# A change to a kernel

A Trainium2 kernel in raw Bass. Each change is traced through the code before it is run; then its result is given, and at the end why.

## The inputs

From the reference program:

~~~python
D_MODEL = 1024
BATCH = 1
SEQ = 256
DEPTH = 1
GRID_W = 64
CTX_LEN = 256
N_MIXERS = 2
N_HEADS = 16
HEAD_DIM = D_MODEL // N_HEADS
NA_MAX_ROWS = 8
NA_COLS = 16
POOL_SIZES = (2, 4, 8, 16)
N_POOL_GROUPS = len(POOL_SIZES)
POOL_GROUP_DIM = D_MODEL // N_POOL_GROUPS
N_EXPERTS = 32
TOP_K = 4
D_EXPERT = D_MODEL
SWIGLU_LIMIT = 7.0
SWIGLU_ALPHA = 1.702
RMS_EPS = 1e-6
N_ATTN_LAYERS = (DEPTH + N_MIXERS - 1) // N_MIXERS
N_POOL_LAYERS = DEPTH // N_MIXERS
kernel_name = 'hybrid_natten_pool_moe_dit'
_drawn_inputs = setup_inputs
def setup_inputs(seed: int = 0) -> dict:
    key = jax.random.key(seed)
    ks = jax.random.split(key, 20)
    f32 = jnp.float32
    D = D_MODEL
    nrm = lambda k, shape, s: jax.random.normal(k, shape, f32) * s
    return {
        'x': nrm(ks[0], (BATCH, SEQ, D), 1.0),
        'c': nrm(ks[1], (BATCH, D), 1.0),
        'ctx': nrm(ks[2], (BATCH, CTX_LEN, D), 1.0),
        'c_ctx': nrm(ks[3], (D,), 1.0),
        'ada_w': nrm(ks[4], (DEPTH, D, 6 * D), 0.5 * D ** -0.5),
        'ada_b': nrm(ks[5], (DEPTH, 6 * D), 0.02),
        'norm_g': 1.0 + nrm(ks[6], (DEPTH, 4, D), 0.05),
        'na_w_qkv': nrm(ks[7], (N_ATTN_LAYERS, D, 3 * D), D ** -0.5),
        'na_w_o': nrm(ks[8], (N_ATTN_LAYERS, D, D), D ** -0.5),
        'na_rpb': nrm(ks[9], (N_ATTN_LAYERS, N_HEADS, 2 * NA_MAX_ROWS - 1, 2 * NA_COLS - 1), 0.1),
        'pool_w': nrm(ks[10], (N_POOL_LAYERS, N_POOL_GROUPS, POOL_GROUP_DIM, POOL_GROUP_DIM), POOL_GROUP_DIM ** -0.5),
        'pool_b': nrm(ks[11], (N_POOL_LAYERS, N_POOL_GROUPS, POOL_GROUP_DIM), 0.02),
        'pool_scale': 1.0 + nrm(ks[12], (N_POOL_LAYERS, D), 0.1),
        'moe_w_router': nrm(ks[13], (DEPTH, D, N_EXPERTS), D ** -0.5),
        'moe_b_router': nrm(ks[14], (DEPTH, N_EXPERTS), 0.01),
        'moe_w_up': nrm(ks[15], (DEPTH, N_EXPERTS, D, 2 * D_EXPERT), D ** -0.5),
        'moe_b_up': nrm(ks[16], (DEPTH, N_EXPERTS, 2 * D_EXPERT), 0.02),
        'moe_w_down': nrm(ks[17], (DEPTH, N_EXPERTS, D_EXPERT, D), D_EXPERT ** -0.5),
        'moe_b_down': nrm(ks[18], (DEPTH, N_EXPERTS, D), 0.02),
    }
def setup_inputs(seed=0):
    import zlib
    import numpy as np
    out = dict(_drawn_inputs(seed))
    spreads = {}
    factors = {'na_rpb': 4.332, 'moe_b_up': 8.0, 'moe_b_down': 8.0, 'moe_b_router': 2.778}
    for name, (base, spread) in spreads.items():
        noise = np.random.default_rng([zlib.crc32(name.encode()), seed]).standard_normal(out[name].shape)
        drawn = base * np.exp(spread * noise) if base else spread * noise
        out[name] = __import__('jax').numpy.asarray(drawn.astype(out[name].dtype))
    for name, factor in factors.items():
        out[name] = (out[name] * factor).astype(out[name].dtype)
    return out
~~~

## The kernel

This version passes the check below. Parts that the changes do not touch are left out, as marked.

~~~python
from contextlib import ExitStack
import concourse.bass as bass
import numpy as np
from concourse import mybir
from concourse.alu_op_type import AluOpType as ALU
F32 = mybir.dt.float32
F32R = mybir.dt.float32r
BF16 = mybir.dt.bfloat16
I32 = mybir.dt.int32
ACT = mybir.ActivationFunctionType
AX = mybir.AxisListType
P = 128
D = 1024
TOK = 256
CTX = 256
KC = D // P
HEADS, HD = 16, 64
GRID_W, ROWS, WIN = 64, 4, 16
RPB_ROWS, RPB_COLS = 15, 31
E, TOPK = 32, 4
SLOTS = 64
MAX_EXTRA = (TOK * TOPK) // SLOTS - 1
NCOL = E + MAX_EXTRA + 1
EPS = 1e-6
NEG = -1.0e30
NOT_A_LOGIT = -3.0e38
LIMIT, ALPHA = 7.0, 1.702
HALF = 512
RING = 12
ADA0, QK, VV, ADA1, ADA2, WO, EXP = 0, 8, 16, 20, 28, 36, 40
PER, UPS = 6, 4
BIAS_SLOTS, BIAS_ROWS = 10, 6
def build(nc, x, c, ctx_in, c_ctx, ada_w, ada_b, norm_g, w_qkv, w_o, rpb, w_router, b_router,
          w_up, b_up, w_down, b_down, out):
    with ExitStack() as st:
        def sb(name, shape, dt=F32):
            return st.enter_context(nc.sbuf_tensor(name, shape, dt))
        def also(name, shape):
            with nc.sbuf_tensor(name, shape, F32R) as tensor:
                return tensor
        def sem(name):
            return st.enter_context(nc.semaphore(name))
        pair = [st.enter_context(nc.psum_tensor(f"pair{i}", [P, 2, HALF], F32)) for i in range(4)]
        bank = [pair[i // 2][:, i % 2, :] for i in range(8)]
        ring_low = also("ring_low", [P, RING, 2048])
        ring = sb("ring", [P, RING, 2048])
        tokens = sb("tokens", [P, 4, D])
        bias = tokens[:, :, :].rearrange("p a d -> p (a d)")[:, 0:BIAS_SLOTS * BIAS_ROWS * GRID_W].rearrange(
            "p (b c) -> p b c", c=BIAS_ROWS * GRID_W)
        hT_low_mem = also("hT_low", [P, KC * 512])
        hT_low = hT_low_mem[:, :].rearrange("p (k t) -> p k t", k=KC)
        hT_mem = sb("hT_mem", [P, KC * 512])
        hT = hT_mem[:, :].rearrange("p (k t) -> p k t", k=KC)
        oT = hT_mem[:, 0:2048].rearrange("p (k t) -> p k t", k=KC)
        acc = hT_mem[:, 2048:4096].rearrange("p (t d) -> p t d", t=2)
        kT_mem = sb("kT_mem", [P, KC * 512])
        kT = kT_mem[:, :].rearrange("p (k t) -> p k t", k=KC)
        x1 = kT_mem[:, 0:2048].rearrange("p (t d) -> p t d", t=2)
        x1T = kT_mem[:, 2048:4096].rearrange("p (k t) -> p k t", k=KC)
        q_mem = sb("q_mem", [P, KC * TOK])
        qT = q_mem[:, :].rearrange("p (k t) -> p k t", k=KC)
        h2 = q_mem[:, :].rearrange("p (t d) -> p t d", t=2)
# ... lines 63 to 81 left out
        mod_high, mod = [], []
# ... lines 83 to 91 left out
        adab = sb("adab", [P, 3, HALF])
# ... lines 93 to 103 left out
        ident = sb("ident", [P, P])
        ones = sb("ones", [P, P])
        before = sb("before", [P, P])
        sel = sb("sel", [P, 2, P])
        pmod = sb("pmod", [P, 1])
# ... lines 109 to 124 left out
        rinv = sb("rinv", [P, 2, 2])
        wr = sb("wr", [P, KC, E])
        br = sb("br", [P, E])
        bup = tokens[0:E, 0:2, :].rearrange("p a d -> p (a d)")
        xe = hT_mem[:, 0:HALF]
        bup_parts = tokens[:, 2, :].bitcast(BF16)[0:3 * E, :]
        bup_part = hT_mem[0:E, 2048:3072].bitcast(BF16)
        bdown = tokens[0:E, 3, :]
        rank_e, gate_e2 = small[:, 6:8, :], small[:, 4:6, :]
        rT, blocks, first = mod[1][0:E, 0:TOK], mod[1][0:E, 256:260], mod[1][0:E, 260:261]
        owner, base, place, inside = (mod[1][0:E, a:a + NCOL] for a in (320, 384, 448, 512))
        owner3 = mod[1][0:3 * E, 576:576 + NCOL]
        bsel = mod[1][0:3 * E, 640:640 + SLOTS // 2].bitcast(BF16)
        gate_slot = sb("gate_slot", [P, 1])
        rank_col = sb("rank_col", [P, 2, NCOL])
        gate_col = sb("gate_col", [P, 2, NCOL])
        block_no = sb("block_no", [E, NCOL])
        whose_i = sb("whose_i", [1, NCOL], I32)
        ends_i = sb("ends_i", [1, E], I32)
        slot_in = [sem(f"slot_in{i}") for i in range(RING)]
        expert_in = [sem(f"expert_in{j}") for j in range(PER)]
        ring_free = sem("ring_free")
# ... lines 147 to 156 left out
        dve_step = sem("dve_step")
        adab_zero = sem("adab_zero")
        c_sig, c_silu, c_T, cond_ready = sem("c_sig"), sem("c_silu"), sem("c_T"), sem("cond_ready")
        rows_ready, bc_done = sem("rows_ready"), sem("bc_done")
# ... lines 161 to 164 left out
        bias_ready, bias_used = sem("bias_ready"), sem("bias_used")
        s_done, max_ready, exp_ready = sem("s_done"), sem("max_ready"), sem("exp_ready")
# ... lines 167 to 176 left out
        counts_done, blocks_ready, first_done = sem("counts_done"), sem("blocks_ready"), sem("first_done")
        owner_ready, rT_done, rT_ready, tables_done = sem("owner_ready"), sem("rT_done"), sem("rT_ready"), sem("tables_done")
        tables_ready, rank_ready, bsel_ready, bup_split = sem("tables_ready"), sem("rank_ready"), sem("bsel_ready"), sem("bup_split")
# ... lines 180 to 183 left out
        sig_ready, pre_ready, act_ready = sem("sig_ready"), sem("pre_ready"), sem("act_ready")
        aT_low, aT_high, aT_dve, aT_act = sem("aT_low"), sem("aT_high"), sem("aT_dve"), sem("aT_act")
        y_ready, y_split, slot_gates = sem("y_ready"), sem("y_split"), sem("slot_gates")
        part_done, acc_done = sem("part_done"), sem("acc_done")
        gated, fin_ready = sem("gated"), sem("fin_ready")
        def chunk_here(eng, n):
            eng.wait_ge(slot_in[n % RING], 16 * (n // RING + 1))
        def expert_chunk_here(eng, e, j):
            eng.wait_ge(expert_in[j], e * 16 + 16)
        def expert_chunk(j):
            s = (EXP + 2 * j) % RING
            return ring[:, s:s + 2, :].rearrange("p s n -> p (s n)")
        def proj_here(eng, i):
            if i % 8 == 7:
                eng.wait_ge(split_used, i + 1)
            else:
                eng.wait_ge(proj_done, i + 1 - i // 8)
        def step_columns(s):
            what, k = s // KC, s % KC
            if what < 2:
                return (QK + k) % RING, slice(D * what, D * what + D)
            return (VV + k // 2) % RING, slice(D * (k % 2), D * (k % 2) + D)
        def token_rows(src):
            return src[0].rearrange("(t p) d -> p t d", p=P)
        def by_row(t):
            return t.rearrange("p (r c) -> p r c", c=GRID_W)
        def backwards(t):
            return by_row(t)[:, :, ::-1]
        def wchunk(n):
            return ring[:, n % RING, :]
        def wpair(n, i):
            return ring[:, (n + i // 2) % RING, D * (i % 2):D * (i % 2) + D]
        def load_bias(eng, h):
            s = h % BIAS_SLOTS
            for half in range(2):
# ... lines 219 to 221 left out
                eng.dma_start(dst.rearrange("p (i c) -> p i c", i=BIAS_ROWS), src).then_inc(in_bias[s], 16)
        def number_of_blocks(eng):
            eng.wait_ge(tables_ready, 1)
            return eng.value_load(ends_i[0:1, E - 1:E], min_val=E, max_val=E + MAX_EXTRA)
        LAST_BANKS = ((6, 7), (0, 1))
        TR_BANK = [2 + i % 6 for i in range(8)]
        BC1 = [(0, 0), (0, 1), (0, 2), (0, 3)]
        DUOS = HEADS
        MASK_AT = [5 + i for i in range(HEADS - BIAS_SLOTS)]
        BC_AT = [1, 3, 5, 7]
# ... lines 232 to 234 left out
        def _(sp):
# ... lines 236 to 274 left out
                load(n)
            up_2k = w_up[0].rearrange("e (j p k) n -> e j p (k n)", p=P, k=2)
            down_4k = w_down[0].rearrange("e (j p k) n -> e j p (k n)", p=P, k=4)
            def load_expert(e, j):
                src = (up_2k[bass.ds(e, 1), j] if j < UPS else down_4k[bass.ds(e, 1), j - UPS])
                sp.dma_start(expert_chunk(j), src.rearrange("a p n -> (a p) n")).then_inc(expert_in[j], 16)
            def expert(e, blocks_before):
                for j in range(PER):
                    sp.wait_ge(ring_free, blocks_before * PER + (EXP - PER + j + 1))
                    load_expert(e, j)
            for j in range(PER):
                sp.wait_ge(ring_free, EXP - RING + 2 * j + 2)
                load_expert(0, j)
            sp.wait_ge(tables_ready, 1)
            with sp.Fori(1, E) as e:
                blocks_before = sp.value_load(ends_i[0:1, bass.ds(e - 1, 1)], min_val=1, max_val=E + MAX_EXTRA)
                expert(e, blocks_before)
            for t in range(2):
                for i in range(2):
                    h = slice(HALF * i, HALF * i + HALF)
# ... lines 295 to 382 left out
        def _(sc):
# ... lines 384 to 464 left out
            def take_part_logit(t):
                sc.wait_ge(part_logit_done, t + 1)
                s.activation(part_logit[:, t, :], bank[4 + 2 * t][:, 0:P], ACT.Copy).then_inc(part_logit_ready, 1)
            sc.wait_ge(s_done, DUOS)
            sc.dma_start(x1, token_rows(x)).then_inc(in_res, 16)
            sc.wait_ge(bias_used, DUOS)
            sc.dma_start(bup, b_up[0]).then_inc(in_bup, 16)
            sc.dma_start(bdown, b_down[0]).then_inc(in_bdown, 16)
            for t in range(2):
                if t == 1:
# ... lines 475 to 497 left out
            def take_xT(b):
                sc.wait_ge(xeT_done, b + 1)
                s.activation(xT, bank[3][:, :].rearrange("p (j s) -> p j s", j=4), ACT.Copy).then_inc(xT_ready, 1)
# ... lines 501 to 506 left out
            def block_step(b, is_first=False):
                sc.wait_ge(combT_done, b + 1)
                if not is_first:
                    sc.wait_ge(combT_ready, b)
                    sc.wait_ge(y_split, b)
                s.activation(comb_gates, bank[4][:, 0:TOK], ACT.Copy, accum_out=gate_slot[:, :]).then_inc(slot_gates, 1)
                sc.wait_ge(glu_ready, b + 1)
                s.activation(sig, glu, ACT.Sigmoid, scale=ALPHA).then_inc(sig_ready, 1)
                take_xe(b + 1)
                sc.wait_ge(aT_high, b + 1)
                s.activation(aT[:, 2:4, :], bank[4][:, 0:TOK].rearrange("p (j s) -> p j s", j=2),
                             ACT.Copy).then_inc(aT_act, 1)
                take_xT(b + 1)
                sc.wait_ge(ring_free, b * PER + (EXP + PER))
                sc.wait_ge(slot_gates, b + 1)
                if not is_first:
                    sc.wait_ge(part_done, b * 4 + 4)
                s.activation(y_high, bank[2][:, :], ACT.Copy, scale=gate_slot[:, 0:1]).then_inc(y_ready, 1)
# ... lines 525 to 534 left out
        def _(ve):
            d = nc.vector
            steps = [0]
            def step(ins):
                ins.then_inc(dve_step, 1)
                steps[0] += 1
                ve.wait_ge(dve_step, steps[0])
# ... lines 542 to 546 left out
            ve.wait_ge(consts, 9)
            d.tensor_scalar(sel[:, 0, :], ones[:, :], 1.0, pmod[:, 0:1], ALU.subtract, ALU.is_equal)
            step(d.tensor_scalar(sel[:, 1, :], ones[:, :], pmod[:, 0:1], None, ALU.is_equal))
            def mean_squares(k, src, cols):
                d.tensor_scalar(ms[:, k, 0:cols], src, 1.0 / D, EPS, ALU.mult, ALU.add).then_inc(ms_ready, 1)
            for part in range(2):
                ve.wait_ge(ssq_ready, 2 * part + 2)
# ... lines 554 to 683 left out
            for i in range(2):
                ve.wait_ge(bc_done, 4 + i + 1)
                h = slice(HALF * i, HALF * i + HALF)
                d.scalar_tensor_tensor(scale2[:, h], bank[i][:, :], 1.0, gain[:, h], ALU.add, ALU.mult).then_inc(bc_dve, 1)
            ve.wait_ge(in_bup, 16)
            step(d.tensor_copy(bup_parts[0:E, :], bup))
            step(d.tensor_tensor(bup, bup, bup_parts[0:E, :], ALU.subtract))
            step(d.tensor_copy(bup_part, bup))
            step(d.tensor_tensor(bup, bup, bup_part, ALU.subtract))
# ... lines 693 to 744 left out
            def make_comb(ranks, gates, b):
                for t in range(2):
                    ins = d.tensor_scalar(comb[:, t, :, :], slot_no[:, :, :], ranks[:, t, bass.ds(b, 1)],
                                          gates[:, t, bass.ds(b, 1)], ALU.is_equal, ALU.mult)
                ins.then_inc(comb_ready, 1)
            def make_bsel(b):
                d.tensor_copy(bsel, owner3[:, bass.ds(b, 1)].to_broadcast([3 * E, SLOTS])).then_inc(bsel_ready, 1)
# ... lines 752 to 758 left out
                d.tensor_scalar(gate_e2[:, t, :], gate_e[:, t, :], top[:, t, 11:12], None, ALU.mult).then_inc(gates_ready, 1)
            ve.wait_ge(gates_ready, 2)
            ve.wait_ge(counts_done, 1)
            step(d.tensor_copy(blocks[:, 3:4], bank[6][0:E, 0:1]))
            step(d.tensor_scalar(blocks[:, 0:1], blocks[:, 3:4], float(SLOTS), 1.0, ALU.is_gt, ALU.add))
            step(d.tensor_scalar(blocks[:, 1:2], blocks[:, 3:4], float(2 * SLOTS), blocks[:, 0:1], ALU.is_gt, ALU.add))
            d.tensor_scalar(blocks[:, 2:3], blocks[:, 3:4], float(3 * SLOTS), blocks[:, 1:2], ALU.is_gt, ALU.add).then_inc(blocks_ready, 1)
            make_comb(rank_e, gate_e2, 0)
            ve.wait_ge(first_done, 1)
            ve.wait_ge(blocks_ready, 1)
            step(d.tensor_copy(first, bank[6][0:E, 0:1]))
            step(d.tensor_scalar(place, block_no[:, :], first, None, ALU.subtract))
            step(d.tensor_scalar(inside, place, blocks[:, 2:3], None, ALU.is_lt))
            step(d.scalar_tensor_tensor(owner, place, 0.0, inside, ALU.is_ge, ALU.mult))
            d.scalar_tensor_tensor(base, place, -float(SLOTS), owner, ALU.mult, ALU.mult).then_inc(owner_ready, 1)
            for i in range(3):
                ins = d.tensor_copy(owner3[E * i:E * i + E, :], owner)
            step(ins)
            make_bsel(0)
            ve.wait_ge(tables_done, 1)
            d.tensor_copy(whose_i[:, :], bank[6][0:1, 64:64 + NCOL])
            d.tensor_copy(ends_i[:, :], bank[6][0:1, 128:128 + E])
            d.tensor_copy(rank_col[:, :, :], bank[5][:, 0:2 * NCOL].rearrange("p (t b) -> p t b", t=2))
            ins = d.tensor_copy(gate_col[:, :, :], bank[5][:, 2 * NCOL:4 * NCOL].rearrange("p (t b) -> p t b", t=2))
            ins.then_inc(tables_ready, 1)
# ... lines 784 to 792 left out
            def block_step(b, is_first=False):
                ve.wait_ge(gather_done, b + 1)
                make_pick(rank_col, b + 1)
                if not is_first:
                    ve.wait_ge(acc_done, b * 4)
                add_part(0, b, is_first)
                add_part(1, b, is_first)
                ve.wait_ge(slot_gates, b + 1)
                d.tensor_scalar(combT, comb_gates.rearrange("p (t s) -> p t s", t=2), 0.0, None, ALU.is_gt).then_inc(combT_ready, 1)
                ve.wait_ge(glu_done, b + 1)
                d.tensor_scalar(glu, bank[0][:, :], LIMIT, None, ALU.min).then_inc(glu_ready, 1)
                ve.wait_ge(glu_ready, b + 1)
                ve.wait_ge(sig_ready, b + 1)
                d.tensor_tensor(glu, glu, sig, ALU.mult).then_inc(pre_ready, 1)
                ve.wait_ge(ring_free, b * PER + (EXP + UPS))
                d.tensor_scalar(lin, bank[1][:, :], LIMIT, -LIMIT, ALU.min, ALU.max).then_inc(lin_ready, 1)
                ve.wait_ge(pre_ready, b + 1)
                ve.wait_ge(lin_ready, b + 1)
                d.scalar_tensor_tensor(act, lin, 1.0, glu, ALU.add, ALU.mult).then_inc(act_ready, 1)
                ve.wait_ge(aT_low, b + 1)
                d.tensor_copy(aT[:, 0:2, :], bank[5][:, 0:TOK].rearrange("p (j s) -> p j s", j=2)).then_inc(aT_dve, 1)
                make_bsel(b + 1)
                make_comb(rank_col, gate_col, b + 1)
                ve.wait_ge(y_ready, b + 1)
                d.scalar_tensor_tensor(y_low, bank[2][:, :], gate_slot[:, 0:1], y_high, ALU.mult, ALU.subtract).then_inc(y_split, 1)
# ... lines 818 to 844 left out
        def _(pe):
# ... lines 846 to 852 left out
            def idle_products(dst, count):
                for _ in range(count):
                    mm(dst[:, 0:P], ident[:, :], ident[:, :], start=True, stop=True)
# ... lines 856 to 1019 left out
            mm(bank[0][:, E:2 * E], before[:, :], mask[:, 1, :], start=False, stop=True).then_inc(rank_done, 1)
            idle_products(bank[4], 3)
            pe.wait_ge(h2_ready, 2)
            def gather(b):
                pe.wait_ge(pick_ready, b + 1)
                for t in range(2):
                    for n in range(2):
                        last = mm(bank[3][64 * n:64 * n + 64, :], pick[:, t, :], h2[:, t, HALF * n:HALF * n + HALF],
                                  start=t == 0, stop=t == 1)
                last.then_inc(gather_done, 1)
            def transpose_xe(b):
                pe.wait_ge(xe_ready, b + 1)
                for j in range(4):
                    c0 = 2 * P * (j // 2) + j % 2
                    last = tr(bank[3][:, P * j:P * j + P], xe[:, c0:c0 + 2 * P - 1:2], ident[:, :])
                last.then_inc(xeT_done, 1)
# ... lines 1036 to 1046 left out
            for t in range(2):
                last = tr(bank[7][0:E, P * t:P * t + P], rank_e[:, t, :], ident[:, :])
            last.then_inc(rT_done, 1)
            pe.wait_ge(blocks_ready, 1)
            mm(bank[6][0:E, 0:1], before[0:E, 0:E], blocks[:, 2:3], start=True, stop=True).then_inc(first_done, 1)
            def make_tables():
                pe.wait_ge(owner_ready, 1)
                pe.wait_ge(rT_ready, 1)
                mm(bank[6][0:1, 64:64 + NCOL], pmod[0:E, 0:1], owner, start=True, stop=True)
                mm(bank[6][0:1, 128:128 + E], blocks[:, 2:3], before[0:E, 0:E], start=True, stop=False)
                mm(bank[6][0:1, 128:128 + E], blocks[:, 2:3], ident[0:E, 0:E], start=False, stop=True)
                for t in range(2):
                    mm(bank[5][:, NCOL * t:NCOL * t + NCOL], rT[:, P * t:P * t + P], owner, start=True, stop=False)
                    mm(bank[5][:, NCOL * t:NCOL * t + NCOL], ones[0:E, :], base, start=False, stop=True)
                for t in range(2):
                    last = mm(bank[5][:, NCOL * (2 + t):NCOL * (3 + t)], gT[:, P * t:P * t + P], owner, start=True, stop=True)
                last.then_inc(tables_done, 1)
            def start_sums(t):
                pe.wait_ge(in_bdown, 16)
                if t == 0:
                    pe.wait_ge(tables_ready, 1)
                else:
                    pe.wait_ge(acc_done, 2)
                for n in range(2):
                    mm(bank[6 + n][:, :], gT[:, P * t:P * t + P], bdown[:, HALF * n:HALF * n + HALF],
                       start=True, stop=True).then_inc(part_done, 1)
            def combine(t, b, banks=(6, 7)):
                if banks == (6, 7):
                    pe.wait_ge(acc_done, b * 4 + 2 * t)
                for n in range(2):
                    mm(bank[banks[n]][:, :], combT[64 * n:64 * n + 64, t, :], y_high[64 * n:64 * n + 64, :],
                       start=True, stop=False)
                for n in range(2):
                    mm(bank[banks[n]][:, :], combT[64 * n:64 * n + 64, t, :], y_low[64 * n:64 * n + 64, :],
                       start=False, stop=True).then_inc(part_done, 1)
            def block_step(b, e, is_first=False):
                def up(half, k):
                    w = expert_chunk(k // 2)[:, 2 * D * (k % 2):2 * D * (k % 2) + 2 * D]
                    for n in range(2):
                        c0 = D * half + HALF * n
                        last = mm(bank[half][64 * n:64 * n + 64, :], xT[:, k % 4, 64 * (k // 4):64 * (k // 4) + 64],
                                  w[:, c0:c0 + HALF], start=is_first and k == 0, stop=k == KC - 1)
                    return last
                def add_bias(half):
                    for n in range(2):
                        c0 = D * half + HALF * n
                        mm(bank[half][64 * n:64 * n + 64, :], bsel, bup_parts[:, c0:c0 + HALF],
                           start=not is_first, stop=False)
                def up_chunk(j):
                    expert_chunk_here(pe, e, j)
                    for k in (2 * j, 2 * j + 1):
                        up(0, k)
                        last = up(1, k)
                    last.then_inc(ring_free, 1)
                if not is_first:
                    pe.wait_ge(bsel_ready, b + 1)
                    add_bias(0)
                    add_bias(1)
                pe.wait_ge(xT_ready, b + 1)
                up_chunk(0)
                if is_first:
                    make_tables()
                else:
                    pe.wait_ge(y_split, b)
                    pe.wait_ge(combT_ready, b)
                    combine(0, b)
                up_chunk(1)
                if is_first:
                    start_sums(0)
                else:
                    combine(1, b)
                up_chunk(2)
                if is_first:
                    start_sums(1)
                    pe.wait_ge(bsel_ready, 1)
                    add_bias(0)
                    add_bias(1)
                pe.wait_ge(comb_ready, b + 1)
                for t in range(2):
                    last = tr(bank[4][:, P * t:P * t + P], comb[:, t, :, :].rearrange("p a s -> p (a s)"), ident[:, :])
                last.then_inc(combT_done, 1)
                expert_chunk_here(pe, e, UPS - 1)
                up(0, KC - 2)
                up(0, KC - 1).then_inc(glu_done, 1)
                up(1, KC - 2)
                up(1, KC - 1).then_inc(ring_free, 1)
                gather(b + 1)
                pe.wait_ge(act_ready, b + 1)
                for j in range(2):
                    last = tr(bank[5][:, P * j:P * j + P], act[:, j:HALF:4], ident[:, :])
# ... lines 1137 to 1144 left out
                for k in range(KC):
                    half, j = k // 4, k % 4
                    if j == 0:
                        expert_chunk_here(pe, e, UPS + half)
                    w = expert_chunk(UPS + half)[:, D * j:D * j + D]
                    for n in range(2):
                        last = mm(bank[2][64 * n:64 * n + 64, :], aT[:, j, 64 * half:64 * half + 64],
                                  w[:, HALF * n:HALF * n + HALF], start=k == 0, stop=k == KC - 1)
                    if j == 3:
                        last.then_inc(ring_free, 1)
            pe.wait_ge(bup_split, 1)
            block_step(0, 0, is_first=True)
            last_block = number_of_blocks(pe)
            with pe.Fori(1, last_block) as b:
                e = pe.value_load(whose_i[0:1, bass.ds(b, 1)], min_val=0, max_val=E - 1)
                block_step(b, e)
            pe.wait_ge(y_split, last_block)
            pe.wait_ge(combT_ready, last_block)
            combine(0, last_block, LAST_BANKS[0])
            combine(1, last_block, LAST_BANKS[1])
_INS = ["x", "c", "ctx", "c_ctx", "ada_w", "ada_b", "norm_g", "na_w_qkv", "na_w_o", "na_rpb", "moe_w_router",
        "moe_b_router", "moe_w_up", "moe_b_up", "moe_w_down", "moe_b_down"]
def kernel(**inputs):
    import concourse.bacc as bacc
    from concourse.bass_utils import run_bass_kernel_spmd
    nc = bacc.Bacc("TRN2", target_bir_lowering=False, num_devices=1)
    arrays, args = {}, []
    for name in _INS:
        a = np.ascontiguousarray(inputs[name])
        arrays[f"in_{name}"] = a
        args.append(nc.dram_tensor(f"in_{name}", a.shape, mybir.dt.from_np(a.dtype), kind="ExternalInput").ap())
    args.append(nc.dram_tensor("out_x", (1, TOK, D), F32, kind="ExternalOutput").ap())
# ... lines 1177 to 1180 left out
~~~

## The check

Each version is built for the chip and then run in the instruction-level simulator with its race detector on. The run must end, and the outputs must be finite and agree with the reference within bounds. A version can fail by a data race, a semaphore race, a deadlock, NaN or inf, wrong values, a read of memory that it has not written, or a refusal by the build. The simulator fills memory that was never written with NaN and refuses most reads of bytes that still belong to an earlier tile. The race detector takes semaphore waits and drains, with what follows from them, as order. Queue order serves between TensorE's matmuls and transposes, except in the row-tile case below; on another engine it does not order a compute instruction's write after an earlier compute instruction's read, whatever the distance. It also counts as data races, when nothing orders them, two engines on one PSUM bank and 32-partition quadrant, reads included; two matmuls from different row tiles of one tiling mode into one bank and quadrant; and two Pool instructions in which different Q7 cores both read or both write the same 16 partitions, the cores being counted from each operand's start partition. A wait on an engine's compute instruction covers its earlier compute instructions. Most reads of SBUF or PSUM bytes last written under another tensor's name are refused, padding included.

## Change 1, to the kernel above

~~~diff
--- before.py
+++ after.py
@@ -20,7 +20,12 @@
 E, TOPK = 32, 4
 SLOTS = 64
 MAX_EXTRA = (TOK * TOPK) // SLOTS - 1
-NCOL = E + MAX_EXTRA + 1
+TWICE = (6, 14, 22)
+SECOND = E - 1
+FIXED_PLACES = E - 1
+PLACE_OF = [p for p in range(FIXED_PLACES) for _ in range(2 if p in TWICE else 1)] + [FIXED_PLACES]
+FIXED = len(PLACE_OF) - 1
+NCOL = FIXED + 1 + MAX_EXTRA + 1
 EPS = 1e-6
 NEG = -1.0e30
 NOT_A_LOGIT = -3.0e38
@@ -29,6 +34,7 @@
 RING = 12
 ADA0, QK, VV, ADA1, ADA2, WO, EXP = 0, 8, 16, 20, 28, 36, 40
 PER, UPS = 6, 4
+BUFS = 8
 BIAS_SLOTS, BIAS_ROWS = 10, 6
 def build(nc, x, c, ctx_in, c_ctx, ada_w, ada_b, norm_g, w_qkv, w_o, rpb, w_router, b_router,
           w_up, b_up, w_down, b_down, out):
@@ -44,7 +50,9 @@
         bank = [pair[i // 2][:, i % 2, :] for i in range(8)]
         ring_low = also("ring_low", [P, RING, 2048])
         ring = sb("ring", [P, RING, 2048])
+        kT_mem = sb("kT_mem", [P, KC * 512])
         tokens = sb("tokens", [P, 4, D])
+        extra = sb("extra", [P, 3 * D])
         bias = tokens[:, :, :].rearrange("p a d -> p (a d)")[:, 0:BIAS_SLOTS * BIAS_ROWS * GRID_W].rearrange(
             "p (b c) -> p b c", c=BIAS_ROWS * GRID_W)
         hT_low_mem = also("hT_low", [P, KC * 512])
@@ -53,10 +61,9 @@
         hT = hT_mem[:, :].rearrange("p (k t) -> p k t", k=KC)
         oT = hT_mem[:, 0:2048].rearrange("p (k t) -> p k t", k=KC)
         acc = hT_mem[:, 2048:4096].rearrange("p (t d) -> p t d", t=2)
-        kT_mem = sb("kT_mem", [P, KC * 512])
         kT = kT_mem[:, :].rearrange("p (k t) -> p k t", k=KC)
-        x1 = kT_mem[:, 0:2048].rearrange("p (t d) -> p t d", t=2)
-        x1T = kT_mem[:, 2048:4096].rearrange("p (k t) -> p k t", k=KC)
+        x1 = extra[:, 0:2048].rearrange("p (t d) -> p t d", t=2)
+        x1T = hT_mem[:, 2048:4096].rearrange("p (k t) -> p k t", k=KC)
         q_mem = sb("q_mem", [P, KC * TOK])
         qT = q_mem[:, :].rearrange("p (k t) -> p k t", k=KC)
         h2 = q_mem[:, :].rearrange("p (t d) -> p t d", t=2)
@@ -125,13 +132,16 @@
         rinv = sb("rinv", [P, 2, 2])
         wr = sb("wr", [P, KC, E])
         br = sb("br", [P, E])
-        bup = tokens[0:E, 0:2, :].rearrange("p a d -> p (a d)")
+        bup = q_mem[0:E, :]
         xe = hT_mem[:, 0:HALF]
-        bup_parts = tokens[:, 2, :].bitcast(BF16)[0:3 * E, :]
+        bup_parts = adab[:, 0:2, :].rearrange("p g n -> p (g n)").bitcast(BF16)[0:3 * E, :]
         bup_part = hT_mem[0:E, 2048:3072].bitcast(BF16)
-        bdown = tokens[0:E, 3, :]
+        bdown = extra[0:E, 2048:3072]
         rank_e, gate_e2 = small[:, 6:8, :], small[:, 4:6, :]
         rT, blocks, first = mod[1][0:E, 0:TOK], mod[1][0:E, 256:260], mod[1][0:E, 260:261]
+        heavy, my_turn, twice, over, done = (mod[1][0:E, a:a + 1] for a in range(264, 269))
+        light_turn, heavy_lead, chosen_turn, upto, extra_blocks = (mod[1][0:E, a:a + 1] for a in range(272, 277))
+        owner_fixed, owner_over, base_over, base_fixed = (mod[1][0:E, a:a + NCOL] for a in (704, 768, 832, 896))
         owner, base, place, inside = (mod[1][0:E, a:a + NCOL] for a in (320, 384, 448, 512))
         owner3 = mod[1][0:3 * E, 576:576 + NCOL]
         bsel = mod[1][0:3 * E, 640:640 + SLOTS // 2].bitcast(BF16)
@@ -140,7 +150,10 @@
         gate_col = sb("gate_col", [P, 2, NCOL])
         block_no = sb("block_no", [E, NCOL])
         whose_i = sb("whose_i", [1, NCOL], I32)
-        ends_i = sb("ends_i", [1, E], I32)
+        total_i = sb("total_i", [1, 1], I32)
+        turn = sb("turn", [E, NCOL])
+        turn_rank = sb("turn_rank", [E, NCOL])
+        middle, last_one, number = sb("middle", [E, 1]), sb("last_one", [E, 1]), sb("number", [E, 1])
         slot_in = [sem(f"slot_in{i}") for i in range(RING)]
         expert_in = [sem(f"expert_in{j}") for j in range(PER)]
         ring_free = sem("ring_free")
@@ -184,15 +197,23 @@
         sig_ready, pre_ready, act_ready = sem("sig_ready"), sem("pre_ready"), sem("act_ready")
         aT_low, aT_high, aT_dve, aT_act = sem("aT_low"), sem("aT_high"), sem("aT_dve"), sem("aT_act")
         y_ready, y_split, slot_gates = sem("y_ready"), sem("y_split"), sem("slot_gates")
+        lin_done, y_done = sem("lin_done"), sem("y_done")
+        heavy_ready, heavy_counted, over_ready = sem("heavy_ready"), sem("heavy_counted"), sem("over_ready")
         part_done, acc_done = sem("part_done"), sem("acc_done")
         gated, fin_ready = sem("gated"), sem("fin_ready")
         def chunk_here(eng, n):
             eng.wait_ge(slot_in[n % RING], 16 * (n // RING + 1))
-        def expert_chunk_here(eng, e, j):
-            eng.wait_ge(expert_in[j], e * 16 + 16)
-        def expert_chunk(j):
-            s = (EXP + 2 * j) % RING
-            return ring[:, s:s + 2, :].rearrange("p s n -> p (s n)")
+        def expert_chunk_here(eng, p, j):
+            eng.wait_ge(expert_in[j], p * 16 + 16)
+        def slot_of(n):
+            return (n + 8) % RING
+        def expert_chunk(p, j):
+            i = (PER * p + j) % BUFS
+            if i == 0:
+                return kT_mem[:, :]
+            if i == 1:
+                return tokens[:, :, :].rearrange("p a d -> p (a d)")
+            return ring[:, 2 * i - 4:2 * i - 2, :].rearrange("p s n -> p (s n)")
         def proj_here(eng, i):
             if i % 8 == 7:
                 eng.wait_ge(split_used, i + 1)
@@ -201,8 +222,8 @@
         def step_columns(s):
             what, k = s // KC, s % KC
             if what < 2:
-                return (QK + k) % RING, slice(D * what, D * what + D)
-            return (VV + k // 2) % RING, slice(D * (k % 2), D * (k % 2) + D)
+                return slot_of(QK + k), slice(D * what, D * what + D)
+            return slot_of(VV + k // 2), slice(D * (k % 2), D * (k % 2) + D)
         def token_rows(src):
             return src[0].rearrange("(t p) d -> p t d", p=P)
         def by_row(t):
@@ -210,9 +231,9 @@
         def backwards(t):
             return by_row(t)[:, :, ::-1]
         def wchunk(n):
-            return ring[:, n % RING, :]
+            return ring[:, slot_of(n), :]
         def wpair(n, i):
-            return ring[:, (n + i // 2) % RING, D * (i % 2):D * (i % 2) + D]
+            return ring[:, slot_of(n + i // 2), D * (i % 2):D * (i % 2) + D]
         def load_bias(eng, h):
             s = h % BIAS_SLOTS
             for half in range(2):
@@ -222,7 +243,7 @@
                 eng.dma_start(dst.rearrange("p (i c) -> p i c", i=BIAS_ROWS), src).then_inc(in_bias[s], 16)
         def number_of_blocks(eng):
             eng.wait_ge(tables_ready, 1)
-            return eng.value_load(ends_i[0:1, E - 1:E], min_val=E, max_val=E + MAX_EXTRA)
+            return eng.value_load(total_i[0:1, 0:1], min_val=FIXED + 1, max_val=FIXED + 1 + MAX_EXTRA)
         LAST_BANKS = ((6, 7), (0, 1))
         TR_BANK = [2 + i % 6 for i in range(8)]
         BC1 = [(0, 0), (0, 1), (0, 2), (0, 3)]
@@ -275,20 +296,36 @@
                 load(n)
             up_2k = w_up[0].rearrange("e (j p k) n -> e j p (k n)", p=P, k=2)
             down_4k = w_down[0].rearrange("e (j p k) n -> e j p (k n)", p=P, k=4)
-            def load_expert(e, j):
+            def load_chunk(e, j, p):
                 src = (up_2k[bass.ds(e, 1), j] if j < UPS else down_4k[bass.ds(e, 1), j - UPS])
-                sp.dma_start(expert_chunk(j), src.rearrange("a p n -> (a p) n")).then_inc(expert_in[j], 16)
-            def expert(e, blocks_before):
+                sp.dma_start(expert_chunk(p, j), src.rearrange("a p n -> (a p) n")).then_inc(expert_in[j], 16)
+            def load_expert(e, p, chunks=range(PER)):
+                for j in chunks:
+                    sp.wait_ge(ring_free, EXP + PER * p + j - BUFS + 1)
+                    sp.wait_ge(expert_in[j], 16 * p)
+                    load_chunk(e, j, p)
+            for j in range(2, PER):
+                sp.wait_ge(ring_free, ADA2 + 2 * (j - 2) + 2)
+                load_chunk(0, j, 0)
+            sp.wait_ge(s_done, DUOS)
+            load_chunk(0, 0, 0)
+            sp.wait_ge(bias_used, DUOS)
+            load_chunk(0, 1, 0)
+            for j in range(2):
+                sp.wait_ge(ring_free, WO + 2 * j + 2)
+                sp.wait_ge(expert_in[j], 16)
+                load_chunk(SECOND, j, 1)
+            load_expert(SECOND, 1, range(2, PER))
+            sp.wait_ge(tables_ready, 1)
+            for p in range(2, FIXED_PLACES):
+                b = PLACE_OF.index(p)
+                load_expert(sp.value_load(whose_i[0:1, b:b + 1], min_val=0, max_val=E - 1), p)
+            last_block = number_of_blocks(sp)
+            with sp.Fori(FIXED, last_block) as b:
+                e = sp.value_load(whose_i[0:1, bass.ds(b, 1)], min_val=0, max_val=E - 1)
                 for j in range(PER):
-                    sp.wait_ge(ring_free, blocks_before * PER + (EXP - PER + j + 1))
-                    load_expert(e, j)
-            for j in range(PER):
-                sp.wait_ge(ring_free, EXP - RING + 2 * j + 2)
-                load_expert(0, j)
-            sp.wait_ge(tables_ready, 1)
-            with sp.Fori(1, E) as e:
-                blocks_before = sp.value_load(ends_i[0:1, bass.ds(e - 1, 1)], min_val=1, max_val=E + MAX_EXTRA)
-                expert(e, blocks_before)
+                    sp.wait_ge(ring_free, b * PER + (EXP + PER * (FIXED_PLACES - FIXED - 1) + j + 1))
+                    load_chunk(e, j, FIXED_PLACES)
             for t in range(2):
                 for i in range(2):
                     h = slice(HALF * i, HALF * i + HALF)
@@ -467,7 +504,6 @@
                 s.activation(part_logit[:, t, :], bank[4 + 2 * t][:, 0:P], ACT.Copy).then_inc(part_logit_ready, 1)
             sc.wait_ge(s_done, DUOS)
             sc.dma_start(x1, token_rows(x)).then_inc(in_res, 16)
-            sc.wait_ge(bias_used, DUOS)
             sc.dma_start(bup, b_up[0]).then_inc(in_bup, 16)
             sc.dma_start(bdown, b_down[0]).then_inc(in_bdown, 16)
             for t in range(2):
@@ -517,7 +553,7 @@
                 s.activation(aT[:, 2:4, :], bank[4][:, 0:TOK].rearrange("p (j s) -> p j s", j=2),
                              ACT.Copy).then_inc(aT_act, 1)
                 take_xT(b + 1)
-                sc.wait_ge(ring_free, b * PER + (EXP + PER))
+                sc.wait_ge(y_done, b + 1)
                 sc.wait_ge(slot_gates, b + 1)
                 if not is_first:
                     sc.wait_ge(part_done, b * 4 + 4)
@@ -547,6 +583,31 @@
             ve.wait_ge(consts, 9)
             d.tensor_scalar(sel[:, 0, :], ones[:, :], 1.0, pmod[:, 0:1], ALU.subtract, ALU.is_equal)
             step(d.tensor_scalar(sel[:, 1, :], ones[:, :], pmod[:, 0:1], None, ALU.is_equal))
+            def make_turns():
+                d.memset(turn[:, FIXED + 1:NCOL], -1.0)
+                d.memset(turn_rank[:, :], 0.0)
+                lights = [p for p in range(2, E) if p not in TWICE]
+                turns = {0: 0, 1: 1} | {p: 2 + i for i, p in enumerate(TWICE)} | {
+                    p: 2 + len(TWICE) + i for i, p in enumerate(lights)}
+                b = 0
+                while b <= FIXED:
+                    end = b + 1
+                    if PLACE_OF[b] in TWICE:
+                        end = b + 2
+                        d.memset(turn[:, b:end], float(turns[PLACE_OF[b]]))
+                    else:
+                        while end <= FIXED and turns[PLACE_OF[end]] - end == turns[PLACE_OF[b]] - b:
+                            end += 1
+                        d.tensor_scalar(turn[:, b:end], block_no[:, b:end], float(turns[PLACE_OF[b]] - b), None, ALU.add)
+                    b = end
+                d.tensor_scalar(number[:, :], pmod[0:E, :], 1.0, None, ALU.add)
+                d.tensor_scalar(last_one[:, :], pmod[0:E, :], float(SECOND), None, ALU.is_equal)
+                step(d.tensor_scalar(middle[:, :], pmod[0:E, :], float(SECOND), None, ALU.is_lt))
+                for p in TWICE:
+                    b = PLACE_OF.index(p) + 1
+                    d.memset(turn_rank[:, b:b + 1], -float(SLOTS))
+                step(d.scalar_tensor_tensor(middle[:, :], pmod[0:E, :], 0.0, middle[:, :], ALU.is_gt, ALU.mult))
+            make_turns()
             def mean_squares(k, src, cols):
                 d.tensor_scalar(ms[:, k, 0:cols], src, 1.0 / D, EPS, ALU.mult, ALU.add).then_inc(ms_ready, 1)
             for part in range(2):
@@ -686,6 +747,7 @@
                 h = slice(HALF * i, HALF * i + HALF)
                 d.scalar_tensor_tensor(scale2[:, h], bank[i][:, :], 1.0, gain[:, h], ALU.add, ALU.mult).then_inc(bc_dve, 1)
             ve.wait_ge(in_bup, 16)
+            ve.wait_ge(bc_done, 8)
             step(d.tensor_copy(bup_parts[0:E, :], bup))
             step(d.tensor_tensor(bup, bup, bup_parts[0:E, :], ALU.subtract))
             step(d.tensor_copy(bup_part, bup))
@@ -759,25 +821,46 @@
                 d.tensor_scalar(gate_e2[:, t, :], gate_e[:, t, :], top[:, t, 11:12], None, ALU.mult).then_inc(gates_ready, 1)
             ve.wait_ge(gates_ready, 2)
             ve.wait_ge(counts_done, 1)
+            d.tensor_scalar(heavy, bank[6][0:E, 0:1], float(SLOTS), middle[:, 0:1], ALU.is_gt, ALU.mult).then_inc(heavy_ready, 1)
             step(d.tensor_copy(blocks[:, 3:4], bank[6][0:E, 0:1]))
             step(d.tensor_scalar(blocks[:, 0:1], blocks[:, 3:4], float(SLOTS), 1.0, ALU.is_gt, ALU.add))
             step(d.tensor_scalar(blocks[:, 1:2], blocks[:, 3:4], float(2 * SLOTS), blocks[:, 0:1], ALU.is_gt, ALU.add))
-            d.tensor_scalar(blocks[:, 2:3], blocks[:, 3:4], float(3 * SLOTS), blocks[:, 1:2], ALU.is_gt, ALU.add).then_inc(blocks_ready, 1)
+            step(d.tensor_scalar(blocks[:, 2:3], blocks[:, 3:4], float(3 * SLOTS), blocks[:, 1:2], ALU.is_gt, ALU.add))
             make_comb(rank_e, gate_e2, 0)
+            for i in range(3):
+                ins = d.tensor_scalar(owner3[E * i:E * i + E, 0:1], pmod[E * i:E * i + E, 0:1], 0.0, None, ALU.is_equal)
+            step(ins)
+            make_bsel(0)
+            ve.wait_ge(heavy_counted, 1)
+            heavies_before, heavies = bank[6][0:E, 8:9], bank[6][0:E, 9:10]
+            step(d.tensor_scalar(light_turn, heavies, number[:, 0:1], None, ALU.add))
+            step(d.tensor_tensor(light_turn, light_turn, heavies_before, ALU.subtract))
+            step(d.scalar_tensor_tensor(heavy_lead, heavies_before, 2.0, light_turn, ALU.add, ALU.subtract))
+            step(d.scalar_tensor_tensor(chosen_turn, heavy_lead, heavy, light_turn, ALU.mult, ALU.add))
+            step(d.tensor_scalar(my_turn, chosen_turn, middle[:, 0:1], last_one[:, 0:1], ALU.mult, ALU.add))
+            step(d.tensor_scalar(upto, my_turn, float(1 + len(TWICE)), None, ALU.is_le))
+            step(d.scalar_tensor_tensor(twice, my_turn, 2.0, upto, ALU.is_ge, ALU.mult))
+            step(d.scalar_tensor_tensor(extra_blocks, blocks[:, 2:3], -1.0, twice, ALU.add, ALU.subtract))
+            d.tensor_scalar(over, extra_blocks, 0.0, None, ALU.max).then_inc(over_ready, 1)
+            d.tensor_scalar(done, twice, 1.0, None, ALU.add)
+            step(d.tensor_scalar(owner_fixed, turn[:, :], my_turn, None, ALU.is_equal))
+            step(d.tensor_tensor(base_fixed, owner_fixed, turn_rank[:, :], ALU.mult))
             ve.wait_ge(first_done, 1)
-            ve.wait_ge(blocks_ready, 1)
-            step(d.tensor_copy(first, bank[6][0:E, 0:1]))
-            step(d.tensor_scalar(place, block_no[:, :], first, None, ALU.subtract))
-            step(d.tensor_scalar(inside, place, blocks[:, 2:3], None, ALU.is_lt))
-            step(d.scalar_tensor_tensor(owner, place, 0.0, inside, ALU.is_ge, ALU.mult))
-            d.scalar_tensor_tensor(base, place, -float(SLOTS), owner, ALU.mult, ALU.mult).then_inc(owner_ready, 1)
-            for i in range(3):
+            ve.wait_ge(over_ready, 1)
+            step(d.tensor_copy(first, bank[6][0:E, 10:11]))
+            step(d.tensor_scalar(place, block_no[:, :], -float(FIXED + 1), first, ALU.add, ALU.subtract))
+            step(d.tensor_scalar(inside, place, over, None, ALU.is_lt))
+            step(d.scalar_tensor_tensor(owner_over, place, 0.0, inside, ALU.is_ge, ALU.mult))
+            step(d.scalar_tensor_tensor(base_over, place, done, owner_over, ALU.add, ALU.mult))
+            d.tensor_tensor(owner, owner_fixed, owner_over, ALU.add)
+            step(d.scalar_tensor_tensor(base, base_over, -float(SLOTS), base_fixed, ALU.mult, ALU.add))
+            d.tensor_copy(owner3[0:E, :], owner).then_inc(owner_ready, 1)
+            for i in range(1, 3):
                 ins = d.tensor_copy(owner3[E * i:E * i + E, :], owner)
             step(ins)
-            make_bsel(0)
             ve.wait_ge(tables_done, 1)
             d.tensor_copy(whose_i[:, :], bank[6][0:1, 64:64 + NCOL])
-            d.tensor_copy(ends_i[:, :], bank[6][0:1, 128:128 + E])
+            d.tensor_scalar(total_i[:, :], bank[6][0:1, 128:129], float(FIXED + 1), None, ALU.add)
             d.tensor_copy(rank_col[:, :, :], bank[5][:, 0:2 * NCOL].rearrange("p (t b) -> p t b", t=2))
             ins = d.tensor_copy(gate_col[:, :, :], bank[5][:, 2 * NCOL:4 * NCOL].rearrange("p (t b) -> p t b", t=2))
             ins.then_inc(tables_ready, 1)
@@ -804,7 +887,7 @@
                 ve.wait_ge(glu_ready, b + 1)
                 ve.wait_ge(sig_ready, b + 1)
                 d.tensor_tensor(glu, glu, sig, ALU.mult).then_inc(pre_ready, 1)
-                ve.wait_ge(ring_free, b * PER + (EXP + UPS))
+                ve.wait_ge(lin_done, b + 1)
                 d.tensor_scalar(lin, bank[1][:, :], LIMIT, -LIMIT, ALU.min, ALU.max).then_inc(lin_ready, 1)
                 ve.wait_ge(pre_ready, b + 1)
                 ve.wait_ge(lin_ready, b + 1)
@@ -1020,12 +1103,14 @@
             mm(bank[0][:, E:2 * E], before[:, :], mask[:, 1, :], start=False, stop=True).then_inc(rank_done, 1)
             idle_products(bank[4], 3)
             pe.wait_ge(h2_ready, 2)
-            def gather(b):
+            def gather(b, frees=False):
                 pe.wait_ge(pick_ready, b + 1)
                 for t in range(2):
                     for n in range(2):
                         last = mm(bank[3][64 * n:64 * n + 64, :], pick[:, t, :], h2[:, t, HALF * n:HALF * n + HALF],
                                   start=t == 0, stop=t == 1)
+                        if (t, n) == (0, 0) and frees:
+                            last.then_inc(ring_free, 1)
                 last.then_inc(gather_done, 1)
             def transpose_xe(b):
                 pe.wait_ge(xe_ready, b + 1)
@@ -1047,14 +1132,17 @@
             for t in range(2):
                 last = tr(bank[7][0:E, P * t:P * t + P], rank_e[:, t, :], ident[:, :])
             last.then_inc(rT_done, 1)
-            pe.wait_ge(blocks_ready, 1)
-            mm(bank[6][0:E, 0:1], before[0:E, 0:E], blocks[:, 2:3], start=True, stop=True).then_inc(first_done, 1)
+            pe.wait_ge(heavy_ready, 1)
+            mm(bank[6][0:E, 8:9], before[0:E, 0:E], heavy, start=True, stop=True)
+            mm(bank[6][0:E, 9:10], ones[0:E, 0:E], heavy, start=True, stop=True).then_inc(heavy_counted, 1)
+            def count_extra():
+                pe.wait_ge(over_ready, 1)
+                mm(bank[6][0:E, 10:11], before[0:E, 0:E], over, start=True, stop=True).then_inc(first_done, 1)
             def make_tables():
                 pe.wait_ge(owner_ready, 1)
                 pe.wait_ge(rT_ready, 1)
                 mm(bank[6][0:1, 64:64 + NCOL], pmod[0:E, 0:1], owner, start=True, stop=True)
-                mm(bank[6][0:1, 128:128 + E], blocks[:, 2:3], before[0:E, 0:E], start=True, stop=False)
-                mm(bank[6][0:1, 128:128 + E], blocks[:, 2:3], ident[0:E, 0:E], start=False, stop=True)
+                mm(bank[6][0:1, 128:129], over, ones[0:E, 0:1], start=True, stop=True)
                 for t in range(2):
                     mm(bank[5][:, NCOL * t:NCOL * t + NCOL], rT[:, P * t:P * t + P], owner, start=True, stop=False)
                     mm(bank[5][:, NCOL * t:NCOL * t + NCOL], ones[0:E, :], base, start=False, stop=True)
@@ -1079,9 +1167,9 @@
                 for n in range(2):
                     mm(bank[banks[n]][:, :], combT[64 * n:64 * n + 64, t, :], y_low[64 * n:64 * n + 64, :],
                        start=False, stop=True).then_inc(part_done, 1)
-            def block_step(b, e, is_first=False):
+            def block_step(b, p, is_first=False, is_again=False, is_last=True):
                 def up(half, k):
-                    w = expert_chunk(k // 2)[:, 2 * D * (k % 2):2 * D * (k % 2) + 2 * D]
+                    w = expert_chunk(p, k // 2)[:, 2 * D * (k % 2):2 * D * (k % 2) + 2 * D]
                     for n in range(2):
                         c0 = D * half + HALF * n
                         last = mm(bank[half][64 * n:64 * n + 64, :], xT[:, k % 4, 64 * (k // 4):64 * (k // 4) + 64],
@@ -1090,14 +1178,21 @@
                 def add_bias(half):
                     for n in range(2):
                         c0 = D * half + HALF * n
-                        mm(bank[half][64 * n:64 * n + 64, :], bsel, bup_parts[:, c0:c0 + HALF],
-                           start=not is_first, stop=False)
+                        ins = mm(bank[half][64 * n:64 * n + 64, :], bsel, bup_parts[:, c0:c0 + HALF],
+                                 start=not is_first, stop=False)
+                        if (half, n) == (0, 0) and not (is_first or is_again):
+                            ins.then_inc(ring_free, 1)
+                def chunk_arrived(j):
+                    if not is_again:
+                        expert_chunk_here(pe, place_no, j)
                 def up_chunk(j):
-                    expert_chunk_here(pe, e, j)
+                    chunk_arrived(j)
                     for k in (2 * j, 2 * j + 1):
                         up(0, k)
                         last = up(1, k)
-                    last.then_inc(ring_free, 1)
+                    if is_last:
+                        last.then_inc(ring_free, 1)
+                place_no = p if is_fixed(b) else b + (FIXED_PLACES - FIXED)
                 if not is_first:
                     pe.wait_ge(bsel_ready, b + 1)
                     add_bias(0)
@@ -1105,18 +1200,19 @@
                 pe.wait_ge(xT_ready, b + 1)
                 up_chunk(0)
                 if is_first:
-                    make_tables()
+                    count_extra()
                 else:
                     pe.wait_ge(y_split, b)
                     pe.wait_ge(combT_ready, b)
                     combine(0, b)
                 up_chunk(1)
                 if is_first:
-                    start_sums(0)
+                    make_tables()
                 else:
                     combine(1, b)
                 up_chunk(2)
                 if is_first:
+                    start_sums(0)
                     start_sums(1)
                     pe.wait_ge(bsel_ready, 1)
                     add_bias(0)
@@ -1125,12 +1221,12 @@
                 for t in range(2):
                     last = tr(bank[4][:, P * t:P * t + P], comb[:, t, :, :].rearrange("p a s -> p (a s)"), ident[:, :])
                 last.then_inc(combT_done, 1)
-                expert_chunk_here(pe, e, UPS - 1)
+                chunk_arrived(UPS - 1)
                 up(0, KC - 2)
                 up(0, KC - 1).then_inc(glu_done, 1)
                 up(1, KC - 2)
-                up(1, KC - 1).then_inc(ring_free, 1)
-                gather(b + 1)
+                up(1, KC - 1).then_inc(lin_done, 1)
+                gather(b + 1, frees=is_last)
                 pe.wait_ge(act_ready, b + 1)
                 for j in range(2):
                     last = tr(bank[5][:, P * j:P * j + P], act[:, j:HALF:4], ident[:, :])
@@ -1145,19 +1241,23 @@
                 for k in range(KC):
                     half, j = k // 4, k % 4
                     if j == 0:
-                        expert_chunk_here(pe, e, UPS + half)
-                    w = expert_chunk(UPS + half)[:, D * j:D * j + D]
+                        chunk_arrived(UPS + half)
+                    w = expert_chunk(p, UPS + half)[:, D * j:D * j + D]
                     for n in range(2):
                         last = mm(bank[2][64 * n:64 * n + 64, :], aT[:, j, 64 * half:64 * half + 64],
                                   w[:, HALF * n:HALF * n + HALF], start=k == 0, stop=k == KC - 1)
-                    if j == 3:
+                    if k == 3 and is_last:
                         last.then_inc(ring_free, 1)
+                last.then_inc(y_done, 1)
+            def is_fixed(b):
+                return isinstance(b, int)
             pe.wait_ge(bup_split, 1)
-            block_step(0, 0, is_first=True)
+            for b in range(FIXED):
+                p = PLACE_OF[b]
+                block_step(b, p, is_first=b == 0, is_again=b > 0 and PLACE_OF[b - 1] == p, is_last=PLACE_OF[b + 1] != p)
             last_block = number_of_blocks(pe)
-            with pe.Fori(1, last_block) as b:
-                e = pe.value_load(whose_i[0:1, bass.ds(b, 1)], min_val=0, max_val=E - 1)
-                block_step(b, e)
+            with pe.Fori(FIXED, last_block) as b:
+                block_step(b, FIXED_PLACES)
             pe.wait_ge(y_split, last_block)
             pe.wait_ge(combT_ready, last_block)
             combine(0, last_block, LAST_BANKS[0])
@@ -1167,7 +1267,7 @@
 def kernel(**inputs):
     import concourse.bacc as bacc
     from concourse.bass_utils import run_bass_kernel_spmd
-    nc = bacc.Bacc("TRN2", target_bir_lowering=False, num_devices=1)
+    nc = bacc.Bacc("TRN2", target_bir_lowering=False, num_devices=1, dynamic_dma_scratch_size=4096)
     arrays, args = {}, []
     for name in _INS:
         a = np.ascontiguousarray(inputs[name])
~~~

### Trace

1. The hunks in diff order:
- Constants: `TWICE`, `PLACE_OF`, `FIXED`, `NCOL` and `BUFS` = 8.
- SBUF map: `extra` added; `x1`, `x1T`, `bup`, `bup_parts` and `bdown` moved; new `mod[1]` columns 264-268, 272-276 and 704 upward; `ends_i` replaced by `total_i`; `turn`, `turn_rank`, `middle`, `last_one` and `number` added.
- Semaphores: `lin_done`, `y_done`, `heavy_ready`, `heavy_counted`, `over_ready`.
- Ring mapping: `slot_of`, `expert_chunk(p, j)` over eight buffers.
- SP: early loads, fixed places, and a loop from `FIXED`.
- ACT: `bias_used` wait removed, `y_done` wait put in.
- DVE: `make_turns`, a `bc_done` 8 wait, new owner arithmetic, and a `lin_done` wait.
- PE: `gather(frees)`, heavy counts in bank 6, `count_extra`, `make_tables` moved, `block_step` rewritten.
- Bacc: scratch of 4096.

2. Constants. There are 31 fixed places, three of them doubled, so `PLACE_OF` has 31 + 3 + 1 = 35 entries and `FIXED` = 34. `NCOL` = 34 + 1 + 15 + 1 = 51. Extra blocks are at most floor(1023/64) = 15, so `last_block` is at most 50 and the look-ahead column 50 exists. Bank 5 holds 204 columns. Bank 6 uses 64:115 and column 128. All of it fits. In `mod[1]` the 51-wide ranges start at least 64 apart and end at 947, with no overlap. The width of `mod[1]` is in omitted lines.

3. Early buffers. `slot_of(n)` = (n+8)%12 sends ADA2 chunks 28..35 to slots 0..7 and WO chunks 36..39 to slots 8..11. Place 0 puts j=2..5 in ring 0:8, waiting for `ring_free` 30, 32, 34 and 36. These are exactly the frees of chunks 28..35. Place 1, j=0,1, has n=6,7 and takes ring 8:12 with waits of 38 and 40, which are the WO frees. j=0 of place 0 takes `kT_mem` after `s_done`; j=1 takes `tokens` after `bias_used`. These agree.

4. Are the later frees counted correctly, given that chunk 5 is freed only by the next block? Per place, `up_chunk` gives three increments, the first `gather` matmul gives the fourth, k==3 gives the fifth, and the next non-repeated block's `add_bias` gives the sixth.
- Place 0 ends its own block at 45; the bias of block 1 gives 46.
- `load_expert(2, j=0)` waits 40+12-8+1 = 45, and j=1 waits 46, for n-8 = 4 and 5.
- A doubled place frees only in its second block, and its second `add_bias` is silent.

Each increment follows its reader on TensorE, whose matmuls complete in program order according to the Trainium skill's TensorE page. The counts hold.

5. Dynamic tail. At b=34 SP waits 34*6+40-24+j+1 = 221+j, the free of place 30's chunk j. Buffers (186+j)%8 = 2..7 were last read by chunks 178+j, freed at 219+j. At b=35 the wait of 227+j is place 31's own free. PE asks `expert_in` for (b-3+1)*16, so 512 at b=34, after 32 loads. The `expert_in` wait before each fixed load from place 1 on keeps two DMAs from sharing a count in flight. In the tail, the `ring_free` wait implies that PE already saw the earlier load.

6. Could SP and PE deadlock? Place 1, j=5 needs `ring_free` 44, which block 0's `gather(1)` supplies. Its `pick_ready` comes from DVE after the tables, and DVE needs nothing from SP there. Place 2, j=1 needs 46, from block 1's bias matmul, which waits only on `bsel_ready`. In block 0 the new order is `count_extra`, then `make_tables`, then both `start_sums`. DVE sends `over_ready`, then `owner_ready`, then `tables_ready` in the same order. No cycle appears.

7. `make_turns`: the `turn` pieces are disjoint. `turn_rank` is cleared before a `step` and gets its three -64 columns afterwards. `middle` is written by a `step` before it is reread. A `step` wait covers earlier DVE instructions, so these are ordered.

8. Owner arithmetic. `owner3` column 0 is stepped before `make_bsel(0)`. Its later overwrite follows many steps, all after the `bsel` copy. `done` and `owner` each have a stepped successor before use. `owner_ready` rides on the `owner3` copy, after `base` has stepped. The definition of `pmod` for partitions 32..95 is in omitted lines.

9. Moved storage. `bup` lands in `q_mem` after `s_done`, and `bup_parts` overwrites `adab` after `bc_done` 8. `x1T` now shares `hT_mem` 2048:3072 with `bup_part`. The lines of `take_x1T` and the split's end are omitted, so this overlap stays undecided. The SBUF total cannot be formed; `extra` adds 12288 bytes per partition and the smaller scratch is set against it.

10. Bank 6 around the counts. DVE now issues:
`d.tensor_scalar(heavy, bank[6][0:E, 0:1], ...).then_inc(heavy_ready, 1)`
`step(d.tensor_copy(blocks[:, 3:4], bank[6][0:E, 0:1]))`
PE issues:
`pe.wait_ge(heavy_ready, 1)`
`mm(bank[6][0:E, 8:9], before[0:E, 0:E], heavy, start=True, stop=True)`
followed by the write of 9:10. Does anything put the `blocks` copy before these matmuls? `heavy_ready` reaches 1 when the first instruction completes, and the copy comes after it. The copy's own increment goes to `dve_step`, and only the DVE wait is shown on it. The previous version had PE wait on `blocks_ready`, raised three instructions after the copy; that wait is gone. Between `rT_done` and the matmul PE has no other wait. An earlier omitted PE wait would have to rest, directly or through another engine's wait, on something DVE raises with or after this copy, and apart from `dve_step` the printed ones there are `comb_ready`, `bsel_ready` and later names, which PE awaits in block 0.

11. Do different columns rescue it? Column 0 is read and columns 8 and 9 are written, all in bank 6, partitions 0..31. The Trainium skill's PSUM page says that a TensorE write and a VectorE access collide per bank and quadrant even at disjoint columns, and that guarding must be by bank and quadrant. In the opposite direction, the copy waits only for `counts_done`, which precedes both matmuls. The pair is therefore unordered both ways.

12. The remaining bank 6 accesses are ordered. `heavy_counted` rides on the second matmul and DVE waits for it. The stepped reads of columns 8 and 9 precede `over_ready`, which `count_extra` awaits. `first` is copied after `first_done` and stepped before `owner_ready`. `start_sums` waits for `tables_ready`, raised after the table reads.

13. Weighing. Ring accounting, the doubled places, the loop tail and block 0's new order all close. Undecided by omission are the width of `mod[1]`, the definition of `pmod` for partitions 32..95, the `x1T` overlap and the space total. The definite finding is the second DVE read of bank 6 against PE's heavy-count matmuls, let loose by the early `heavy_ready` increment. It needs no special data and precedes all expert blocks. The forecast is a PSUM bank conflict reported as a data race.

Verdict before the run: it fails with a data race (chance of passing: 12 in 100).

### Result

The version failed with a data race.

~~~text
PsumBankConflict: PSUM bank conflict (core 0): PE WRITE(pair3) and the earlier DVE READ(pair3) both use PSUM bank 6, partitions 0-31, and nothing orders them: the earlier instruction is DVE instruction #231 and engine PE is only synchronized with DVE instructions through #230.
Prior Instruction I-2716 : DVE TensorCopy out=[dt.float32@mod1_set+259:[[1024, 32], [1, 1]]] in=[dt.float32@pair3_set:[[1024, 32], [1, 1]]]  update:S[dve_step]++1
Current Instruction I-4233 :  PE Matmult wait:S[heavy_ready]>=1 out=[dt.float32@pair3_set+8:[[1024, 32], [1, 1]]] in=[dt.float32@mod1_set+264:[[1024, 32], [1, 1]], dt.float32@before_set:[[128, 32], [1, 32]]] start_tensor_calc=True stop_tensor_calc=True tile_size=(32, 32) tile_position=(0, 0) 
~~~

## Trying a fix

Step 10 found this fault. DVE instruction #231 is the `blocks[:, 3:4]` copy; #230 is the `heavy` instruction whose `heavy_ready` increment releases PE's write at `pair3_set+8`. Stepping the copy before `heavy` puts both bank 6 reads behind the same wait.

~~~diff
--- before.py
+++ after.py
@@ -822,6 +822,6 @@
             ve.wait_ge(gates_ready, 2)
             ve.wait_ge(counts_done, 1)
+            step(d.tensor_copy(blocks[:, 3:4], bank[6][0:E, 0:1]))
             d.tensor_scalar(heavy, bank[6][0:E, 0:1], float(SLOTS), middle[:, 0:1], ALU.is_gt, ALU.mult).then_inc(heavy_ready, 1)
-            step(d.tensor_copy(blocks[:, 3:4], bank[6][0:E, 0:1]))
             step(d.tensor_scalar(blocks[:, 0:1], blocks[:, 3:4], float(SLOTS), 1.0, ALU.is_gt, ALU.add))
             step(d.tensor_scalar(blocks[:, 1:2], blocks[:, 3:4], float(2 * SLOTS), blocks[:, 0:1], ALU.is_gt, ALU.add))
~~~

After the swap, `heavy_ready` rises only when the copy and the `heavy` read have both finished, so PE's writes to columns 8 and 9 follow them. No count or storage changes, and later steps still cover `heavy` before `chosen_turn` reads it. Bank 6's later handoffs close. The risk left is a second fault hidden behind this one, in the unprinted lines around `x1T` and `bup_part`; the build already got through, so a pass is expected. Chance of passing: 86 in 100.

The patched version passed the check.

The run confirms that issuing the copy before `heavy`, whose increment PE awaits, orders both reads of the count ahead of PE's writes to columns 8 and 9, and that no second fault showed in the simulator; the patched version was not run on a chip. The patch cures the fault. It gives up only letting PE start before the copy; heavy and light places stay as the change set them. The printed lines show no other place to mend.

## Why change 1 failed

The deciding rule is the check's: two engines on one PSUM bank and 32-partition quadrant need an order, whatever the columns. Before the change PE waited for `blocks_ready`, raised three instructions after the copy, and that covered it.

A chip could be harmed (not run): by the Trainium skill's PSUM page, such an overlap raises `PSUM_COLLISION` and mostly returns wrong data to the reader, here the token counts behind the block numbers.

The trace in hindsight. Step 10 decided it by placing the copy after the increment that PE awaits; step 11 rightly refused column disjointness as an excuse. The recounted values hold: 35 entries, `FIXED` 34, `NCOL` 51, waits of 44, 45 and 46, 221+j at b=34, and 512 after 32 loads.

Steps 2, 8 and 9 left the width of `mod[1]`, `pmod`, the `x1T` overlap and the space total open on omitted lines. The patched version keeps all of them and passes, so under this check they are harmless. The message's stride of 1024 also gives `mod[1]` its width.

To carry over. When a count is moved to an earlier semaphore so that PE can start sooner, list every DVE read or write of that PSUM bank and quadrant issued after the increment; an increment on a compute instruction covers that instruction and its engine's earlier compute instructions, and a `step` that only DVE waits on gives PE no order by itself.
